# A change to a kernel

A Trainium2 kernel in raw Bass. Each change is traced through the code before it is run; then its result is given, and at the end why.

## The inputs

From the reference program:

~~~python
D_MODEL = 1024
BATCH = 1
SEQ = 512
DEPTH = 1
DEC_BATCH = 8
DEC_SEQ = 4
PAST_LEN = 4096
PAGE_SIZE = 128
H_RET = 4
DK_RET = D_MODEL // H_RET
DV_RET = 2 * DK_RET
D_RET_QK = H_RET * DK_RET
D_RET_V = H_RET * DV_RET
RET_CHUNK = 128
ROPE_BASE = 10000.0
GN_EPS = 1e-5
D_RNN = 1536
RNN_BLOCK = 128
N_RNN_BLOCKS = D_RNN // RNN_BLOCK
CONV_W = 4
LRU_C = 8.0
D_FF = -(-8 * D_MODEL // (3 * 256)) * 256
RMS_EPS = 1e-6
IN_WIDTHS = (D_RET_QK, D_RET_QK, D_RET_V, D_RET_V, D_RNN, D_RNN)
N_IN = sum(IN_WIDTHS)
SPLITS = tuple(int(s) for s in np.cumsum(IN_WIDTHS)[:-1])
kernel_name = "retnet_rglru_parallel_gated_decoder_step"
~~~

The reference program's inputs, by name, type and shape:

~~~text
x_prompt: float32 [1, 512, 1024]
x_sample: float32 [8, 4, 1024]
state_ret: float32 [1, 8, 4, 256, 512]
state_rnn_h: float32 [1, 8, 1536]
state_rnn_conv: float32 [1, 8, 3, 1536]
c_prompt: float32 [1, 1024]
c_sample: float32 [8, 1024]
w_ada: float32 [1, 1024, 6144]
b_ada: float32 [1, 6144]
norm_pre_mix: float32 [1, 1024]
norm_post_mix: float32 [1, 1024]
norm_pre_ffn: float32 [1, 1024]
norm_post_ffn: float32 [1, 1024]
w_in: float32 [1, 1024, 9216]
ret_gn_w: float32 [1, 2048]
w_br_ret: float32 [1, 2048, 1024]
conv_w: float32 [1, 4, 1536]
conv_b: float32 [1, 1536]
w_rg_a: float32 [1, 12, 128, 128]
b_rg_a: float32 [1, 1536]
w_rg_x: float32 [1, 12, 128, 128]
b_rg_x: float32 [1, 1536]
lru_param: float32 [1, 1536]
w_br_rnn: float32 [1, 1536, 1024]
w_mgate: float32 [1, 1024, 2048]
b_mgate: float32 [1, 2048]
w_out: float32 [1, 1024, 1024]
w_ffn_in: float32 [1, 1024, 5632]
w_ffn_out: float32 [1, 2816, 1024]
~~~

## The kernel

This version passes the check below. Parts that the changes do not touch are left out, as marked.

~~~python
from contextlib import ExitStack
import math
import numpy as np
import concourse.bass as bass
from concourse import mybir
ALU = mybir.AluOpType
ACT = mybir.ActivationFunctionType
F32 = mybir.dt.float32
F32R = mybir.dt.float32r
P = 128
D = 1024
KD = D // P
SEQ = 512
NB = 8
TS = 4
NS = NB * TS
T = SEQ + NS
HALF = T // 2
NSEQ = 1 + NB
PAST = 4096
H = 4
DK = 256
DV = 512
DR = 1536
NR = DR // P
# ... lines 26 to 29 left out
GN_EPS = 1e-5
RMS_EPS = 1e-6
# ... lines 32 to 50 stand in the diff
ADA_EARLY = 3
RING = 3
AHEAD = 2
# ... lines 54 to 60 stand in the diff
    return float(np.float32(1.0) - np.float32(2.0) ** np.float32(-5.0 - h))
class Plan:
    def __init__(self):
        self.slabs = []
        self.slab = {}
# ... lines 66 to 73 left out
        self.bank = {}
# ... lines 75 to 79 left out
        self.slab[key] = len(self.slabs)
# ... lines 81 to 98 left out
        for side, key in enumerate(keys):
# ... lines 100 to 106 left out
        self.bank[key] = (b, self.uses[b])
# ... lines 108 to 111 left out
LAST_PARTS = (slice(0, 352), slice(352, T))
HELD = tuple(range(KD - RING, KD))
EARLY = 3
# ... lines 115 to 117 left out
FIRST = 4
PAIRS = NF - FIRST
PRODUCTS = 7
BLOCK = KD // 2 * P
def retention_units(h):
    after = {("v", 0): [], ("v", 1): ["tv0"], ("v", 2): ["tv1"], ("v", 3): ["tv2"], ("k", 0): ["tv3", "tvs"],
             ("q", 0): ["tk"]}
# ... lines 125 to 136 left out
    tiles = [("v", e) for e in range(ET)] + [("k", 0), ("k", 1), ("q", 0), ("q", 1)]
# ... lines 138 to 142 left out
def later_slabs(m, part):
    first = 4 * m + 2 * part
# ... lines 145 to 156 left out
    pl = Plan()
# ... lines 158 to 170 left out
        for half in range(2):
            bank(("mu", h, half))
    def var(h):
        for half in range(2):
# ... lines 175 to 220 left out
        after = retention_units(h)
# ... lines 222 to 248 left out
    for name, m, half in held:
        pl.step((name, m, "w", 0), (name, m, half))
    for key in (("post", 0), ("pre2", 0), ("post", 1), ("pre2", 1)):
        bank(key)
    for half in range(2):
# ... lines 254 to 260 left out
    pl.banks_before = list(pl.uses)
    for m in range(KD - 1):
        pl.whole(("fo", m), 3, FO_PARTS)
    last = ("fo", KD - 1)
# ... lines 265 to 270 left out
    for half in range(2):
# ... lines 272 to 293 left out
def hybrid_layer_kernel(nc, w, out):
    pl = make_plan()
    def val(table, key):
        at, n = table[key]
        return slice(at, at + n)
    with ExitStack() as top:
        def sem(name):
            return top.enter_context(nc.semaphore(name))
        def sb(ctx, name, shape, dt=F32):
            return ctx.enter_context(nc.sbuf_tensor(name, shape, dt))
        ps = top.enter_context(nc.psum_tensor("ps", [P, 8, 512], F32))
# ... lines 305 to 312 left out
        vec = sb(top, "vec", [P, NVEC])
        con = sb(top, "con", [P, NCON])
        mod = sb(top, "mod", [P, 48, NSEQ])
        scale2 = sb(top, "scale2", [P, KD, NSEQ])
        gate1 = sb(top, "gate1", [P, KD, NSEQ])
        gate2 = sb(top, "gate2", [P, KD, NSEQ])
        eps_rms = sb(top, "eps_rms", [P, 1])
# ... lines 320 to 390 left out
        norm = ExitStack()
        mo = sb(norm, "mo", [P, KD, T])
# ... lines 393 to 398 stand in the diff
        s13_raw = sb(ffn, "s13_raw", [P, 2, 2, BLOCK])
        a_tmp = sb(ffn, "a_tmp", [P, 2, T])
        early = ExitStack()
        sb(early, "first_a_hi", [P, EARLY * T])
        early_hi = sb(early, "early_hi", [P, 2 * EARLY, COLS], F32R)
        early_raw0 = sb(early, "early_raw0", [P, 4, COLS])
        sb(early, "first_a_lo", [P, (NF + EARLY) * T - EARLY * T - (2 * EARLY + 4) * COLS])
# ... lines 406 to 412 left out
        a22_raw = a_mem[:, 1, NF - 2, 0:BLOCK]
        x1_sq = early_raw0[:, 0:3, :].rearrange("p s c -> p (s c)")[:, 0:KD * HALF].rearrange("p (k t) -> p k t", k=KD)
# ... lines 415 to 421 stand in the diff
        raw_in = [sem(f"raw_in{i}") for i in range(RAW)]
        early_in = [sem(f"early_in{i}") for i in range(2 * EARLY)]
# ... lines 424 to 440 left out
                                                                        "norm_summed"))
        rs_ready, x_scaled = sem("rs_ready"), sem("x_scaled")
# ... lines 443 to 448 stand in the diff
        hist_ready, tails_saved = sem("hist_ready"), sem("tails_saved")
        xc_ready, u_ready, e_ready, su_ready = sem("xc_ready"), sem("u_ready"), sem("e_ready"), sem("su_ready")
# ... lines 451 to 464 left out
        y_normed, y_added = sem("y_normed"), sem("y_added")
# ... lines 466 to 473 left out
        def ccol(name, i=0, n=None, rows=P):
            a, k = CON[name]
            n = k if n is None else n
            return con[0:rows, a + i:a + i + n]
# ... lines 478 to 505 left out
        def block_columns(w, h, name, k):
            if name == "A22":
                at = HALF + k % 2 * P
                return h[:, k // 2, at:at + P]
            slab, side = {"A11": (0, 0), "A12": (0, 1), "S1": (1, 0), "S3": (1, 1), "S2": (2, 0), "S4": (2, 1)}[name]
            at = side * BLOCK + k * P
            return w[:, place_of(slab), at:at + P]
        def x_block(h, x, name):
            src, part, half = {"B11": (h, 0, 0), "B21": (h, 1, 0), "B22": (h, 1, 1), "XC": (x, 0, 0), "XB": (x, 0, 1),
# ... lines 515 to 518 left out
        def product_banks(p):
            if p % 2:
                return 4, 5, 6
            first, second = (2 * (pl.tile[(name, FIRST - 1)] % 2) for name in ("fg", "fu"))
            return first, first + 1, second
        def products_until(p, n):
            return PRODUCTS * p + n
        def a_count(n):
# ... lines 527 to 532 stand in the diff
            kind, n = pl.place[i]
            if kind == "early":
                return early_hi[:, n, :], early_lo[:, n, :], None
            r = pl.ringed.index(i)
# ... lines 537 to 545 left out
        def wait_full(eng, key):
            b, u = pl.bank[key]
            eng.wait_ge(bank_full[b], u + 1)
        def freed(key):
            b, u = pl.bank[key]
            return bank_free[b], u + 1
        def wait_freed(eng, key):
            eng.wait_ge(*freed(key))
# ... lines 554 to 559 left out
        def states_stored(eng):
            for i in range(STATES):
                eng.wait_ge(s_stored[i], 16 * len(range(i, H * NB, STATES)))
# ... lines 563 to 576 left out
        def scores(j):
            at = sum(SEQ - i * P for i in range(j))
# ... lines 579 to 584 left out
        class Own:
            def __init__(self, eng, step):
                self.eng, self.step, self.count = eng, step, {}
            def done(self, ins, signal=None, value=None, wait=True):
                signal = self.step if signal is None else signal
                ins.then_inc(signal, 1)
                if value is None:
                    value = self.count[id(signal)] = self.count.get(id(signal), 0) + 1
                if wait:
                    self.eng.wait_ge(signal, value)
        block = top.enter_context(nc.Block())
        @block.sync
        def _(sp):
# ... lines 598 to 609 left out
            def load_to(s):
                while nxt[0] <= s and nxt[0] < len(pl.slabs):
                    i = nxt[0]
                    key, cols = pl.slabs[i]
                    place, loaded, _, last = raw_slab(i)
                    if last is not None:
                        sp.wait_ge(lo_ready, last + 1)
                    sp.dma_start(place[:, 0:cols], slab_source(w, key)).then_inc(loaded, 16)
# ... lines 618 to 632 stand in the diff
            sp.dma_start(rg_w[:], w["w_rg"]).then_inc(rg_in, 16)
            def recurrences_done():
# ... lines 635 to 638 left out
            load_to(pl.slab[("bn", 1, "w", 0)])
# ... lines 640 to 656 left out
            sp.dma_start(xr_[:], w["x"]).then_inc(xres_in, 16)
            load_to(pl.slab[("fu", EARLY, "w", 0)])
            sp.wait_ge(x1_ready, 2 * KD)
            sp.dma_start(out["y"], xr_[:]).then_inc(x1_stored, 16)
# ... lines 661 to 686 left out
            cols = LAST_PARTS[1]
            sp.dma_start(xr_[:, :, cols], out["y"][:, :, cols]).then_inc(xres_in, 16)
            load_to(len(pl.slabs) - 1)
            for i, ks in enumerate(LAST_TILES):
                sp.wait_ge(y_done, i + 1)
                sp.dma_start(out["y"][:, ks, cols], xr_[:, ks, cols]).then_inc(stored, 16)
            sp.wait_ge(stored, 16 * (1 + len(LAST_TILES)))
        @block.tensor
        def _(pe):
# ... lines 696 to 699 left out
            def three_passes(dst, s, wcol, x_hi, x_lo, first, last):
                hi, lo, _ = parts_of(s)
# ... lines 702 to 707 left out
            def part_passes(dst, s, wcol, x_hi, x_lo, cols, first, last):
                hi, lo, _ = parts_of(s)
# ... lines 710 to 744 left out
            def modulation(bank, k, slab, last):
                for g in range(GROUPS):
                    mm = nc.tensor.matmul(ps[g * ROWS:(g + 1) * ROWS, bank, 0:ADA_COLS], c_rows[:, k, :],
                                          slab[:, g * ADA_COLS:(g + 1) * ADA_COLS], start=k == 0, stop=k == KD - 1,
                                          skip_group_check=True)
                mm.then_inc(last, 1)
            def ada_turn(rows, dst, signal):
                for j in range(ADA_COLS // P):
                    mm = nc.tensor.transpose(dst[:, j * P:(j + 1) * P], rows[:, j * P:(j + 1) * P], ccol("ident"))
                mm.then_inc(signal, 1)
            def add_squares(half, ks):
                if ks[0] == 0:
                    take_bank(("pre2", half))
# ... lines 758 to 771 stand in the diff
                for half in range(2):
                    mm = nc.tensor.matmul(ps[:, 6 + half, 0:HALF], ccol("ones"),
                                          sq_in[:, k, half * HALF:(half + 1) * HALF],
# ... lines 775 to 805 left out
            first_tiles("gr", range(KD // 2))
            for name in ("xr", "gr"):
                first_tiles(name, range(KD // 2, KD))
            def recurrent_gates(n):
                if n == 0:
                    pe.wait_ge(rg_in, 16)
                pe.wait_ge(xc_ready, n + 1)
                for g, name in enumerate(("r", "i")):
                    dst, full = take_pair((name, n))
# ... lines 815 to 817 left out
                    mm.then_inc(full, 1)
            def turn_later(b):
                pe.wait_ge(*pair_freed(("ad", b)))
                dst, full = take_pair(("adt", b))
# ... lines 822 to 856 left out
            def total(keys, src, ready, value):
                pe.wait_ge(ready, value)
                for half, key in enumerate(keys):
                    dst, full = take_bank(key)
                    nc.tensor.matmul(dst[:, 0:HALF], ccol("ones"), src[:, half * HALF:(half + 1) * HALF],
                                     start=True, stop=True).then_inc(full, 1)
# ... lines 863 to 866 left out
            def turn_v(h, e):
                wait_took(pe, ("v", h, e))
                dst, full = take_bank(("tv", h, e))
                for j in range(JT):
                    mm = nc.tensor.transpose(dst[:, j * P:(j + 1) * P], vf[:, e % 2, j * P:(j + 1) * P], ccol("ident"))
# ... lines 872 to 875 left out
                    mm = nc.tensor.transpose(dst[0:3 * NS, d * P:(d + 1) * P], src[:, d, :], ccol("ident"))
# ... lines 877 to 914 left out
            def final_state(h):
                for half in range(2):
                    wait_freed(pe, ("tk", h, half))
                for d in range(2):
                    dst, full = take_bank(("fs", h, d))
# ... lines 920 to 923 left out
            def cross(h, pair):
# ... lines 925 to 931 left out
                for b in (2 * pair, 2 * pair + 1):
                    u = h * NB + b
                    for d in range(2):
                        g = 2 * (b % 2) + d
                        nc.tensor.matmul(ps[g * NS:(g + 1) * NS, 7, :], q_st[:, d, NS * b:NS * (b + 1)],
                                         state[:, u % STATES, d, :], start=pair == 0, stop=pair == NB // 2 - 1 and g > 0,
                                         skip_group_check=True)
                if pair == NB // 2 - 1:
                    within_samples(h)
            def sample(h, b):
# ... lines 942 to 945 left out
                for d in range(2):
                    dst, full = take_bank(("sn", h, b, d))
# ... lines 948 to 950 left out
            def within_samples(h):
                wait_freed(pe, ("scs", h))
                wait_freed(pe, ("tvs", h))
                nc.tensor.matmul(ps[0:NS, 7, :], pms[:, :], v_raw[0:NS, :], start=False, stop=True,
                                 skip_group_check=True).then_inc(bank_full[7], 1)
            def turn_outputs(h):
                wait_freed(pe, ("os7", h))
                dst, full = take_bank(("os", h))
                for e in range(ET):
                    mm = nc.tensor.transpose(dst[:, e * P:(e + 1) * P], os_tok[:, e * P:(e + 1) * P], ccol("ident"))
                mm.then_inc(full, 1)
# ... lines 962 to 1009 left out
            def half_step(key, k):
                return part_passes(out_half(key), pl.slab[(key[0], key[1], "w", 0)], k * P, h_hi[:, k, :], h_lo[:, k, :],
                                   cols_of(key[2]), k == 0, k == KD - 1)
            for i, key in enumerate(held_halves()):
# ... lines 1014 to 1024 stand in the diff
                    for key in both:
                        claim_half(key)
                    for k in range(KD):
                        if (half, n, k) == (0, EARLY - 1, 0):
# ... lines 1029 to 1034 stand in the diff
                            mm = half_step(key, k)
                            if k == KD - 1:
                                mm.then_inc(multiplied, 1)
            for n in range(EARLY, FIRST):
                project(("fg", n), [KD], h_hi, h_lo)
                project(("fu", n), [KD], h_hi, h_lo)
            def product(bank, block, name, add=False):
# ... lines 1042 to 1082 left out
            last = ("fo", KD - 1)
            claim(last)
            for half in range(2):
                k = 0
                for i, n in enumerate(FO_PARTS):
                    s = pl.slab[(*last, "w", i)]
                    pe.wait_ge(lo_ready, s + 1)
                    for j in range(n):
                        mm = part_passes(out_part(half), s, j * P, a_hi[:, k, :], a_lo[:, k, :], LAST_PARTS[half], k == 0,
# ... lines 1092 to 1107 stand in the diff
            do = own.done
            nxt = [0]
            A = nc.scalar.activation
            def split_to(s):
                while nxt[0] <= s and nxt[0] < len(pl.slabs):
                    i = nxt[0]
                    cols = pl.slabs[i][1]
                    src, loaded, value, _ = raw_slab(i)
                    act.wait_ge(loaded, value)
                    hi, _, last = parts_of(i)
                    if last is not None:
                        act.wait_ge(multiplied, pl.slab_end[last])
                    if last_plain < i <= last_plain + RING:
                        act.wait_ge(product_done, products_until(PAIRS - 1, 4 + i - last_plain - 1))
                    A(hi[:, 0:cols], src[:, 0:cols], ACT.Copy).then_inc(hi_ready, 1)
# ... lines 1123 to 1128 left out
            def hi_of_first(part):
                act.wait_ge(samples_ready, part + 1)
                for k in range(part * KD // 2, (part + 1) * KD // 2):
                    if k % 2:
                        x = x_in[:, k, 0:SEQ]
                        do(A(x, x, ACT.Identity, scale=scale1[:, k, 0:1], bias=mod[:, k, 0:1]))
# ... lines 1135 to 1146 stand in the diff
                    do(A(sq_in[:, k, :], x_in[:, k, :], ACT.Square), sq_ready, wait=False)
            square_input(0)
            act.wait_ge(vec_in, 16)
            act.wait_ge(rows_clear, 1)
            do(A(csil, vec[:, val(VEC, "c")].rearrange("p (k c) -> p k c", k=KD), ACT.Sigmoid), sig_c, wait=False)
            do(A(tiny[:, 0, 0:NR], vec[:, val(VEC, "lru")], ACT.Abs))
            do(A(tiny[:, 1, 0:NR], tiny[:, 0, 0:NR], ACT.Exp, scale=-1.0), lru_e, wait=False)
# ... lines 1154 to 1159 left out
            for b in range(FIRST_BLOCKS):
                act.wait_ge(block_done, KD * (b + 1))
                do(A(ada_row0[:, b, :], ps[:, (2, 7)[b], 0:ADA_COLS], ACT.Copy), row_ready, wait=False)
# ... lines 1163 to 1178 left out
            def roots(tiles):
                for n in tiles:
                    do(A(ee[:, n % 2, :], rr[:, n % 2, :], ACT.Exp, scale=c2n[:, n:n + 1]), e_ready, wait=False)
                for n in tiles:
                    do(A(su[:, n % 2, :], uu[:, n % 2, :], ACT.Sqrt), su_ready, wait=False)
            def modulation_rows(b):
                act.wait_ge(late_used, KD * (b - FIRST_BLOCKS + 1))
                if b > FIRST_BLOCKS:
# ... lines 1187 to 1192 stand in the diff
                    act.wait_ge(xc_ready, n - 1)
                    act.wait_ge(tails_saved, n - 1)
# ... lines 1195 to 1198 left out
                do(A(halves(xc[:, n % 2, :]), t, ACT.Identity, scale=vcol("conv_w", 4 * n + 3), bias=vcol("conv_b", n)),
                   wait=False)
                do(A(xp[:, n % 2, 3:3 + HALF], t[:, 0, :], ACT.Copy), wait=False)
                do(A(xp[:, n % 2, 3 + HALF:3 + SEQ], t[:, 1, 0:SEQ - HALF], ACT.Copy), wait=False)
# ... lines 1203 to 1210 left out
                wait_tile(act, ("gr", n))
                do(A(halves(gelu[:, n % 3, :]), out_tile(("gr", n)), ACT.Gelu_apprx_tanh), *took(("gr", n)), wait=False)
# ... lines 1213 to 1229 left out
            def turned(key, dst, src, **kw):
                wait_full(act, key)
                do(A(dst, src, ACT.Copy, **kw), *freed(key), wait=False)
# ... lines 1233 to 1245 left out
            def unit(h, name):
# ... lines 1247 to 1253 left out
                elif name == "tk":
# ... lines 1255 to 1257 left out
                    for half in range(2):
                        wait_full(act, ("tk", h, half))
                        do(A(k_tok[:, 2 * half, :], spare(("tk", h, half))[:, 0:DK], ACT.Copy,
                             scale=ccol("kdec", 2 * half * H + h, 1)), wait=False)
                        turned(("tk", h, half), k_tok[:, 2 * half + 1, :], spare(("tk", h, half))[:, DK:2 * DK],
                               scale=ccol("kdec", (2 * half + 1) * H + h, 1))
# ... lines 1264 to 1314 left out
            def gated(name, m, gate, added):
# ... lines 1316 to 1319 left out
                do(A(halves(sqn[:, m % 2, :]), t, ACT.Square), sq_ready, wait=False)
                do(A(mo[:, m, 0:HALF], t[:, 0, :], ACT.Copy, scale=gate[:, m, 0:1]), wait=False)
                do(A(mo[:, m, HALF:SEQ], t[:, 1, 0:SEQ - HALF], ACT.Copy, scale=gate[:, m, 0:1]), wait=False)
                do(A(mo[:, m, SEQ:T], t[:, 1, SEQ - HALF:HALF], ACT.Copy), *took((name, m)), wait=False)
            def gated_half(name, m, half, t, gate, added, read):
                wait_tile(act, (name, m, half))
                act.wait_ge(sq_added, added)
                do(A(sqn[:, m % 2, cols_of(half)], t, ACT.Square), sq_ready, wait=False)
                if half == 0:
                    do(A(mo[:, m, 0:HALF], t, ACT.Copy, scale=gate[:, m, 0:1]), *read, wait=False)
                    return
                do(A(mo[:, m, HALF:SEQ], t[:, 0:SEQ - HALF], ACT.Copy, scale=gate[:, m, 0:1]), wait=False)
                do(A(mo[:, m, SEQ:T], t[:, SEQ - HALF:HALF], ACT.Copy), *read, wait=False)
# ... lines 1333 to 1339 left out
            def square_of_sum(half, k):
                act.wait_ge(x1_ready, KD * half + k + 1)
                do(A(x1_sq[:, k, :], xr_[:, k, cols_of(half)], ACT.Square), xsq_ready, wait=False)
            def hi_of_second(half, k):
                act.wait_ge(h_scaled, KD * half + k + 1)
                do(A(h_hi[:, k, prompt_of(half)], mo[:, k, prompt_of(half)], ACT.Identity, bias=mod[:, 3 * KD + k, 0:1]),
                   h_hi_ready, wait=False)
            def keep(half):
                at = prompt_of(half)
                for k in range(KD):
                    act.wait_ge(h_ready, KD * (1 + half) + k + 1)
                    do(A(mo[:, k, at], mo[:, k, at], ACT.Identity, bias=mod[:, 3 * KD + k, 0:1]), h_kept, wait=False)
            def silu_half(n, half):
                wait_tile(act, ("fg", n, half))
                if n >= 2:
                    act.wait_ge(a_ready, EARLY * half + n - 1)
                do(A(a_tmp[:, n % 2, cols_of(half)], out_half(("fg", n, half)), ACT.Silu), half_gated, wait=False)
            act.wait_ge(mix_ready, KD)
            states_stored(act)
            for m in range(KD - len(HELD)):
                split_to(pl.slab[("wo", m + 2, "w", 0)])
                gated("wo", m, gate1, max(m - 2, 1) if m >= 2 else 0)
# ... lines 1362 to 1376 stand in the diff
            keep(0)
# ... lines 1378 to 1384 stand in the diff
            def plain_ahead(key):
                split_to(min(pl.slab[(*key, "w", 0)] + AHEAD, last_plain))
            def hi_of_sum(i):
                act.wait_ge(x_summed, i + 1)
                name = ("XC", "XB", "XA", "XD")[i]
                do(A(x_block(None, x_hi, name), x_block(None, mo, name), ACT.Copy), x_hi_ready, wait=False)
# ... lines 1391 to 1400 left out
            def hi_of_blocks(p, slab):
# ... lines 1402 to 1416 left out
                elif slab < 3:
                    act.wait_ge(multiplied, pl.slab_end[pl.ringed[pl.ringed.index(last_plain) + 1 + slab - RING]])
# ... lines 1419 to 1421 left out
            def copy_part(p, i, product):
# ... lines 1423 to 1425 left out
                q, _, t = product_banks(p)
                do(A(copied(i), ps[:, t if i == 1 else q, 0:HALF], ACT.Copy), part_copied, wait=False)
# ... lines 1428 to 1433 left out
            for n in range(EARLY, FIRST):
                plain_ahead(("fg", n))
                act.wait_ge(a_ready, EARLY + n - 1 if n >= EARLY + 2 else n + 2)
# ... lines 1437 to 1458 left out
            for m in range(KD - 1):
                ahead(("fo", m), 2)
                gated("fo", m, gate2, KD + max(m - 2, 1) if m >= 2 else 0)
                if m == 0:
                    do(A(sqn[:, 1, 0:1], eps_rms[:, 0:1], ACT.Sqrt), wait=False)
            ahead(("fo", KD - 1), 2)
            last = KD - 1
            for part, cols in enumerate(LAST_PARTS):
                t, end = out_part(part), min(cols.stop, SEQ)
                wait_tile(act, ("fo", last, part))
                act.wait_ge(sq_added, KD + KD - 3)
                do(A(sqn[:, last % 2, cols], t, ACT.Square), sq_ready, wait=False)
                do(A(mo[:, last, cols.start:end], t[:, 0:end - cols.start], ACT.Copy, scale=gate2[:, last, 0:1]),
                   *((None, None) if part else (mo_ready, 2)), wait=False)
# ... lines 1473 to 1479 stand in the diff
            do = own.done
            V = nc.vector
            nxt = [0]
            def split_to(s):
                while nxt[0] <= s and nxt[0] < len(pl.slabs):
                    i = nxt[0]
                    cols = pl.slabs[i][1]
                    dve.wait_ge(hi_ready, i + 1)
                    hi, lo, _ = parts_of(i)
# ... lines 1489 to 1496 left out
            def all_samples(x):
                return x[:, :, SEQ:T].rearrange("p k (b t) -> p k b t", t=TS)
            def for_samples(vals):
                return vals[:, :, 1:NSEQ].unsqueeze(3).to_broadcast([P, KD, NB, TS])
            def lo_of_input(first, x, k):
                dve.wait_ge(h_hi_ready, first + k + 1)
# ... lines 1503 to 1518 left out
            def add_bias(tile, src, g, n):
                per = ADA_COLS // P
                bias = vcol("b_ada", tile, per * n).rearrange("p (g j) -> p g j", j=per)
# ... lines 1522 to 1528 left out
            def first_input(part):
                ks = slice(part * KD // 2, (part + 1) * KD // 2)
                dve.wait_ge(turned0, part + 1)
# ... lines 1532 to 1557 left out
                    do(V.scalar_tensor_tensor(c, p[:, j:j + SEQ], vcol("conv_w", 4 * n + j), c, ALU.mult, ALU.add),
                       wait=False)
                    do(V.scalar_tensor_tensor(cs, s[:, :, j:j + TS], vcol("conv_w", 4 * n + j), cs, ALU.mult, ALU.add),
                       xc_ready if j == 2 else None)
# ... lines 1562 to 1576 left out
                do(V.tensor_tensor(h0a[:], first_a, vcol("h0", NB * n, NB), ALU.mult))
# ... lines 1578 to 1614 left out
            do(V.tensor_tensor(gate1[:], mod[:, 2 * KD:3 * KD, :], channels("n_post"), ALU.mult))
            do(V.scalar_tensor_tensor(scale2[:], mod[:, 4 * KD:5 * KD, :], 1.0, channels("n_pre2"), ALU.add, ALU.mult))
            do(V.tensor_tensor(gate2[:], mod[:, 5 * KD:6 * KD, :], channels("n_post2"), ALU.mult))
# ... lines 1618 to 1665 left out
                    do(V.scalar_tensor_tensor(x, x, vcol("gn", ET * h + e), rs_gn, ALU.mult, ALU.mult))
# ... lines 1667 to 1772 left out
            def add_to_norm(ready, m, cols, signal):
                dve.wait_ge(sq_ready, KD + ready)
                a = sqn[:, 0, cols] if m == 1 else rsn[:, cols]
                do(V.tensor_tensor(rsn[:, cols], a, sqn[:, m % 2, cols], ALU.add), signal)
            whole = slice(0, T)
            items = [(m, whole) for m in range(KD - len(HELD))] + [(m, cols_of(half)) for half in range(2) for m in HELD]
# ... lines 1779 to 1803 stand in the diff
                        dve.wait_ge(h_hi_ready, KD * (1 + half) + k)
                        do(V.scalar_tensor_tensor(h_lo[:, k - 1, at], mo[:, k - 1, at], mod[:, 3 * KD + k - 1, 0:1],
                                                  h_hi[:, k - 1, at].bitcast(F32), ALU.add, ALU.subtract), h_ready)
            def product_half(n, half):
                key = ("fu", n, half)
                t = a_tmp[:, n % 2, cols_of(half)]
                dve.wait_ge(half_gated, EARLY * half + n + 1)
# ... lines 1811 to 1813 left out
            for m, cols in items[0:KD - len(HELD)]:
                split_to(pl.slab[("wo", m + 2, "w", 0)])
                if m:
                    add_to_norm(m + 1, m, cols, sq_added)
            split_to(pl.slab[("wo", KD - 1, "w", 0)])
            for m in HELD:
                add_held(0, m)
            split_to(pl.slab[("fu", EARLY - 1, "w", 0)])
# ... lines 1822 to 1837 stand in the diff
                    product_half(0, 0)
            hs2 = mo[:, :, SEQ:T]
# ... lines 1840 to 1847 stand in the diff
            second_input(1, samples_of_second)
            product_half(2, 0)
# ... lines 1850 to 1879 left out
            gate, up = a_tmp[:, 0, :], a_tmp[:, 1, :]
            def first_row(p, half):
                _, s, t = product_banks(p)
# ... lines 1883 to 1889 left out
            def gated_pair(p):
                dve.wait_ge(half_gated, 2 * EARLY + p + 1)
# ... lines 1892 to 1944 left out
            first = len(items)
            for m in range(KD - 1):
                ahead(("fo", m), 2)
                if m:
                    add_to_norm(first + m + 1, m, whole, sq_added)
# ... lines 1950 to 1975 stand in the diff
        def _(pool):
            own = Own(pool, pool_step)
# ... lines 1978 to 1987 left out
            do(G.tensor_scalar(t, vec[:, val(VEC, "lru")], -1.0, 0.0, ALU.mult, ALU.max))
            do(G.tensor_scalar(s, s, 2.0, 0.0, ALU.mult, ALU.add))
            do(G.tensor_tensor(s, s, t, ALU.add))
# ... lines 1991 to 1996 stand in the diff
                pool.wait_ge(u_ready, n + 1)
                do(G.tensor_tensor(ii[:, n % 2, :], ii[:, n % 2, :], xc[:, n % 2, :], ALU.mult), ix_ready, wait=False)
            def last(n):
# ... lines 2000 to 2005 left out
                do(G.tensor_copy(xs[:, n % 2, :, 0:3], vcol("conv_in", NB * 3 * n, NB * 3).rearrange(
                    "p (b j) -> p b j", j=3)), hist_ready)
# ... lines 2008 to 2031 left out
            for h in range(H):
                for e in range(ET):
# ... lines 2034 to 2036 left out
                    do(G.tensor_copy(v3[:, e, :].rearrange("p (r c) -> p r c", r=3),
                                     vf[:, e % 2, SEQ:T].unsqueeze(1).to_broadcast([P, 3, NS])), v3_ready, wait=False)
# ... lines 2039 to 2041 left out
                do(G.tensor_copy(k3[:].rearrange("p d (r c) -> p d r c", r=3),
                                 k_r[:, :, SEQ:T].unsqueeze(2).to_broadcast([P, 2, 3, NS])), k3_ready, wait=False)
                wait_freed(pool, ("tks", h))
                for b in range(NB):
# ... lines 2046 to 2055 left out
                    if STATES <= u + 2 < H * NB:
                        last = u + 2 - STATES
                        pool.wait_ge(s_stored[last % STATES], 16 * (last // STATES + 1))
# ... lines 2059 to 2072 left out
            for k in range(0, KD, 2):
                pool.wait_ge(y_normed, k + 2)
# ... lines 2075 to 2077 left out
def constants():
    con = np.zeros((P, NCON), np.float32)
    def put(name, rows, a):
        at, n = CON[name]
        con[0:rows, at:at + n] = np.asarray(a, np.float64).reshape(rows, n)
# ... lines 2083 to 2088 stand in the diff
    row = np.arange(3 * NS) % NS
    put("kmask", 3 * NS, [[[ks * math.exp(lg[h] * (TS - 1 - r % TS)) * (r // TS == b) for b in range(NB)]
                           for h in range(H)] for r in row])
    put("sdec", NS, [[[ks * math.exp(lg[h] * (i - j)) * (i // TS == j // TS and i >= j) for i in range(NS)]
                      for h in range(H)] for j in range(NS)])
    put("cross", P, [[[math.exp(lg[h] * (i % TS + 1)) for i in range(NS)] for h in range(H)] for _ in p])
# ... lines 2095 to 2102 left out
    kk, mm = w.shape
    return w.reshape(kk // P, P, mm // P, P).transpose(2, 1, 0, 3).reshape(mm // P, P, kk)
def kernel(**inputs):
# ... lines 2106 to 2108 left out
    at = {}
# ... lines 2110 to 2130 left out
    q, k, v, g, xr, gr = (weight_tiles(win[:, a:b]) for a, b in zip(cuts[:-1], cuts[1:]))
# ... lines 2132 to 2148 left out
    arrays, ins, dst = {}, {}, {}
# ... lines 2150 to 2153 left out
    for name, shape in outs.items():
        dst[name] = nc.dram_tensor(f"out_{name}", shape, F32, kind="ExternalOutput").ap()
# ... lines 2156 to 2159 left out
    last = rnn[:, :, 0:9].transpose(2, 1, 0).reshape(NSEQ, DR)
# ... lines 2161 to 2164 left out
~~~

## The check

Each version is built for the chip and then run in the instruction-level simulator with its race detector on. The run must end, and the outputs must be finite and agree with the reference within bounds. A version can fail by a data race, a semaphore race, a deadlock, NaN or inf, wrong values, a read of memory that it has not written, or a refusal by the build. The simulator fills memory that was never written with NaN and refuses most reads of bytes that still belong to an earlier tile.

## Change 1, to the kernel above

~~~diff
--- before.py
+++ after.py
@@ -32,19 +32,22 @@
 GELU_C = 2.0 * math.sqrt(2.0 / math.pi)
 VEC = {}
 _at = 0
-for _name, _n in (("b_ada", 48), ("n_pre", 8), ("n_post", 8), ("n_pre2", 8), ("n_post2", 8), ("gn", 16),
-                  ("conv_w", NR * 4), ("conv_b", NR), ("b_a", NR), ("b_x", NR), ("lru", NR), ("b_ga", 8),
-                  ("b_gb", 8), ("h0", NR * NB), ("conv_in", NR * NB * 3), ("c", KD * NSEQ)):
+for _name, _n in (("b_ada", 48), ("n_pre", 8), ("lru", NR), ("c", KD * NSEQ), ("n_post", 8), ("n_pre2", 8),
+                  ("n_post2", 8), ("gn", 16), ("conv_w", NR * 4), ("conv_b", NR), ("b_a", NR), ("b_x", NR), ("b_ga", 8),
+                  ("b_gb", 8), ("h0", NR * NB), ("conv_in", NR * NB * 3)):
     VEC[_name] = (_at, _n)
     _at += _n
 NVEC = _at
+FIRST_VEC = VEC["n_post"][0]
+GROUPS = 4
 CON = {}
 _at = 0
 for _name, _n in (("ident", P), ("ones", P), ("kdec", JT * H), ("kmask", H * NB), ("sdec", H * NS),
-                  ("cross", H * NS)):
+                  ("cross", H * NS), ("pick", P)):
     CON[_name] = (_at, _n)
     _at += _n
 NCON = _at
+FIRST_CON = CON["kdec"][0]
 RAW = 2
 STATES = 4
 ADA_RING = 13
@@ -54,7 +57,6 @@
 COLS = 1024
 ADA_BLOCKS = 6
 FIRST_BLOCKS = 2
-GROUPS = 4
 ADA_COLS = COLS // GROUPS
 ROWS = 32
 def gamma(h):
@@ -393,6 +395,7 @@
         xr_ = sb(norm, "x_res", [P, KD, T])
         sqn = sb(norm, "sqn", [P, 2, T])
         rsn = sb(norm, "rsn", [P, T])
+        roots_of = sb(norm, "roots_of", [P, 2, (LAST_PARTS[0].stop - LAST_PARTS[0].start) // GROUPS])
         norm.close()
         x_lo = sb(ffn, "x_lo", [P, KD, T], F32R)
         x_hi = sb(ffn, "x_hi", [P, KD, T], F32R)
@@ -415,7 +418,7 @@
         a_hi = sb(ffn, "a_hi", [P, NF, T], F32R)
         a_lo = sb(ffn, "a_lo", [P, NF, T], F32R)
         ffn.close()
-        vec_in, con_in, rg_in = sem("vec_in"), sem("con_in"), sem("rg_in")
+        vec_in, con_in, rest_in, rg_in = sem("vec_in"), sem("con_in"), sem("rest_in"), sem("rg_in")
         x_loaded = [sem(f"x_loaded{i}") for i in range(4)]
         ada_in = [sem(f"ada_in{i}") for i in range(FIRST_BLOCKS * KD)]
         late_in = ada_in[0:ADA_RING]
@@ -443,6 +446,7 @@
         samples_ready = sem("samples_ready")
         mo_ready, half_gated = sem("mo_ready"), sem("half_gated")
         xsq_ready, h_scaled = sem("xsq_ready"), sem("h_scaled")
+        inverted, spread = sem("inverted"), sem("spread")
         modulated, h_hi_ready, h_ready = sem("modulated"), sem("h_hi_ready"), sem("h_ready")
         sig_c, lru_e = sem("sig_c"), sem("lru_e")
         eps_ready, z_ready, c4_ready = sem("eps_ready"), sem("z_ready"), sem("c4_ready")
@@ -527,6 +531,17 @@
             return 2 * EARLY + max(n - EARLY + 1, 0)
         def cols_of(half):
             return slice(half * HALF, (half + 1) * HALF)
+        NORMS = {("post", 0): cols_of(0), ("pre2", 0): cols_of(0), ("post", 1): cols_of(1), ("pre2", 1): cols_of(1),
+                 ("post2", 0): LAST_PARTS[0], ("post2", 1): LAST_PARTS[1]}
+        def number(key):
+            return list(NORMS).index(key)
+        def quarter(key):
+            return (NORMS[key].stop - NORMS[key].start) // GROUPS
+        def quarter_roots(key):
+            return roots_of[:, number(key) % 2, 0:quarter(key)]
+        def one_over_of(key, cols):
+            at = NORMS[key].start
+            return ps[:, 7, cols.start - at:cols.stop - at]
         def prompt_of(half):
             return slice(half * HALF, HALF if half == 0 else SEQ)
         def parts_of(i):
@@ -618,15 +633,18 @@
                     nxt[0] += 1
             def load_x(i):
                 sp.dma_start(x_in[:, 2 * i:2 * i + 2, :], w["x"][:, 2 * i:2 * i + 2, :]).then_inc(x_loaded[i], 16)
-            sp.dma_start(con[:], w["con"]).then_inc(con_in, 16)
+            sp.dma_start(con[:, 0:FIRST_CON], w["con"][:, 0:FIRST_CON]).then_inc(con_in, 16)
             load_x(0)
-            sp.dma_start(vec[:], w["vec"]).then_inc(vec_in, 16)
+            sp.dma_start(vec[:, 0:FIRST_VEC], w["vec"][:, 0:FIRST_VEC]).then_inc(vec_in, 16)
             for i in range(1, 4):
                 load_x(i)
             for n in range(FIRST_BLOCKS * KD):
                 if n == KD:
                     load_to(pl.slab[("xr", 0, "w", 0)])
                 sp.dma_start(ada_raw[:, n, :], w["w_ada"][n // KD, n % KD]).then_inc(ada_in[n], 16)
+            load_to(pl.slab[("gr", 0, "w", 0)])
+            sp.dma_start(vec[:, FIRST_VEC:], w["vec"][:, FIRST_VEC:]).then_inc(rest_in, 16)
+            sp.dma_start(con[:, FIRST_CON:], w["con"][:, FIRST_CON:]).then_inc(rest_in, 16)
             load_to(pl.slab[("gr", 1, "w", 0)])
             sp.wait_ge(h_ready, KD)
             sp.wait_ge(c4_ready, 1)
@@ -758,14 +776,26 @@
                 dst, full = ps[:, pl.bank[("pre2", half)][0], :], bank_full[pl.bank[("pre2", half)][0]]
                 for k in ks:
                     pe.wait_ge(xsq_ready, KD * half + k + 1)
-                    mm = nc.tensor.matmul(dst[:, 0:HALF], ccol("ones"), x1_sq[:, k, :], start=k == 0, stop=k == KD - 1)
+                    mm = quarter_sums(dst, x1_sq[:, k, :], HALF // GROUPS, k == 0, k == KD - 1)
                 if k == KD - 1:
                     mm.then_inc(full, 1)
-            def total_part(key, cols, value):
+            def quarter_sums(dst, x, n, first, last):
+                for g in range(GROUPS):
+                    mm = nc.tensor.matmul(dst[g * ROWS:(g + 1) * ROWS, 0:n], ccol("ones", 0, ROWS), x[:, g * n:(g + 1) * n],
+                                          start=first, stop=last, skip_group_check=True)
+                return mm
+            def total_part(key, value):
                 pe.wait_ge(norm_summed, value)
                 dst, full = take_bank(key)
-                nc.tensor.matmul(dst[:, 0:cols.stop - cols.start], ccol("ones"), rsn[:, cols], start=True,
-                                 stop=True).then_inc(full, 1)
+                quarter_sums(dst, rsn[:, NORMS[key]], quarter(key), True, True).then_inc(full, 1)
+            def spread_factors(key):
+                pe.wait_ge(inverted, number(key) + 1)
+                n, pick = quarter(key), ccol("pick")
+                for g in range(GROUPS):
+                    mm = nc.tensor.matmul(ps[:, 7, g * n:(g + 1) * n], pick[g * ROWS:(g + 1) * ROWS, :],
+                                          quarter_roots(key)[g * ROWS:(g + 1) * ROWS, :], start=True, stop=True,
+                                          skip_group_check=True)
+                mm.then_inc(spread, 1)
             pe.wait_ge(con_in, 16)
             for k in range(KD):
                 pe.wait_ge(sq_ready, k + 1)
@@ -1014,11 +1044,14 @@
                 claim_half(key)
                 for k in range(KD):
                     if i == len(HELD) and k == KD // 2:
-                        total_part(("post", 0), cols_of(0), 1)
+                        total_part(("post", 0), 1)
+                    if i == len(HELD) and k == KD - 1:
+                        spread_factors(("post", 0))
                     mm = half_step(key, k)
                 mm.then_inc(multiplied, 1)
             add_squares(0, range(KD))
-            total_part(("post", 1), cols_of(1), 2)
+            total_part(("post", 1), 2)
+            spread_factors(("pre2", 0))
             for half in range(2):
                 for n in range(EARLY):
                     both = [(name, n, half) for name in ("fg", "fu")]
@@ -1029,6 +1062,10 @@
                             add_squares(1, range(0, KD - 2))
                         if (half, n, k) == (0, EARLY - 1, 3):
                             add_squares(1, range(KD - 2, KD))
+                        if (half, n, k) == (0, 1, 1):
+                            spread_factors(("post", 1))
+                        if (half, n, k) == (0, EARLY - 1, 5):
+                            spread_factors(("pre2", 1))
                         if n == 0:
                             pe.wait_ge(h_ready, KD * (1 + half) + k + 1)
                         for key in both:
@@ -1092,16 +1129,18 @@
                                          k == NF - 1)
                         k += 1
                         if half and (i, j) == (0, 3):
-                            total_part(("post2", 0), LAST_PARTS[0], 3)
+                            total_part(("post2", 0), 3)
+                        if half and (i, j) == (0, 7):
+                            spread_factors(("post2", 0))
                     if half or i == len(FO_PARTS) - 1:
                         mm.then_inc(multiplied, 1)
             cols = LAST_PARTS[1]
             dst, full = take_bank(("post2", 1))
-            dst = dst[:, 0:cols.stop - cols.start]
             pe.wait_ge(sq_added, 2 * KD - 2)
-            nc.tensor.matmul(dst, ccol("ones"), rsn[:, cols], start=True, stop=False)
+            quarter_sums(dst, rsn[:, cols], quarter(("post2", 1)), True, False)
             pe.wait_ge(sq_ready, SQUARES)
-            nc.tensor.matmul(dst, ccol("ones"), sqn[:, (KD - 1) % 2, cols], start=False, stop=True).then_inc(full, 1)
+            quarter_sums(dst, sqn[:, (KD - 1) % 2, cols], quarter(("post2", 1)), False, True).then_inc(full, 1)
+            spread_factors(("post2", 1))
         @block.scalar
         def _(act):
             own = Own(act, act_step)
@@ -1135,12 +1174,16 @@
                     else:
                         act.wait_ge(modulated, k // 2 + 1)
                     do(A(h_hi[:, k, :], x_in[:, k, :], ACT.Copy), h_hi_ready, wait=False)
-            def std(key, half, dst, n, eps, cols=None):
+            def std(key, half, dst, n, eps):
                 wait_full(act, (*key, half))
                 b = pl.bank[(*key, half)][0]
-                cols = cols_of(half) if cols is None else cols
+                cols = cols_of(half)
                 do(A(dst[:, cols], ps[:, b, 0:cols.stop - cols.start], ACT.Sqrt, bias=eps[:, 0:1], scale=1.0 / n),
                    *freed((*key, half)), wait=False)
+            def roots_of_part(key):
+                wait_full(act, key)
+                do(A(quarter_roots(key), ps[:, pl.bank[key][0], 0:quarter(key)], ACT.Sqrt, bias=eps_rms[:, 0:1],
+                     scale=1.0 / D), *freed(key), wait=False)
             def square_input(i):
                 act.wait_ge(x_loaded[i], 16)
                 for k in (2 * i, 2 * i + 1):
@@ -1187,6 +1230,7 @@
                     wait_pair(act, ("adt", b - 1))
                 do(A(ada_row[:, :], ps[:, 4, 0:ADA_COLS], ACT.Copy), *pair_freed(("ad", b)), wait=False)
             act.wait_ge(h_ready, KD)
+            act.wait_ge(rest_in, 32)
             for n in range(NR):
                 ahead(("xr", n))
                 if n >= 2:
@@ -1362,15 +1406,15 @@
             split_to(pl.slab[("wo", KD - 1, "w", 0)])
             for m in HELD:
                 held_tile(m, 0)
-            std(("post",), 0, rsn, D, eps_rms)
+            roots_of_part(("post", 0))
             split_to(pl.slab[("fu", EARLY - 1, "w", 0)])
             x1 = iter(range(KD))
             for m, n in zip(HELD, (2, 3, 3)):
                 held_tile(m, 1)
                 for _ in range(n):
                     square_of_sum(0, next(x1))
-            std(("pre2",), 0, rsn, D, eps_rms)
-            std(("post",), 1, rsn, D, eps_rms)
+            roots_of_part(("pre2", 0))
+            roots_of_part(("post", 1))
             for k in range(KD):
                 hi_of_second(0, k)
             silu_half(0, 0)
@@ -1378,7 +1422,7 @@
             for k in range(KD):
                 square_of_sum(1, k)
             silu_half(1, 0)
-            std(("pre2",), 1, rsn, D, eps_rms)
+            roots_of_part(("pre2", 1))
             for k in range(KD):
                 hi_of_second(1, k)
             silu_half(2, 0)
@@ -1473,7 +1517,7 @@
                 if part:
                     do(A(mo[:, last, SEQ:T], t[:, SEQ - cols.start:T - cols.start], ACT.Copy), *took(("fo", last)),
                        wait=False)
-                std(("post2",), part, rsn, D, eps_rms, cols)
+                roots_of_part(("post2", part))
         @block.vector
         def _(dve):
             own = Own(dve, dve_step)
@@ -1779,25 +1823,29 @@
             def add_held(half, m):
                 i = items.index((m, cols_of(half)))
                 add_to_norm(i + 1, m, cols_of(half), norm_summed if m == KD - 1 else sq_added)
-            def one_over(key, half):
-                wait_freed(dve, (key, half))
-                r = rsn[:, cols_of(half)]
-                do(V.reciprocal(r, r))
+            def one_over(*key):
+                wait_freed(dve, key)
+                r = quarter_roots(key)
+                do(V.reciprocal(r, r), inverted)
+            def wait_spread(*key):
+                dve.wait_ge(spread, number(key) + 1)
             def add_normed(half, k, signal):
-                y, x, r = (t[:, prompt_of(half)] for t in (mo[:, k, :], xr_[:, k, :], rsn))
-                do(V.tensor_tensor(y, y, r, ALU.mult))
+                y, x = (t[:, prompt_of(half)] for t in (mo[:, k, :], xr_[:, k, :]))
+                do(V.tensor_tensor(y, y, one_over_of(("post", half), prompt_of(half)), ALU.mult))
                 do(V.tensor_tensor(x, x, y, ALU.add), signal, wait=False)
-            def samples_normed(gate):
+            def over_samples(key):
+                return one_over_of(key, slice(SEQ, T)).unsqueeze(1).to_broadcast([P, KD, NS])
+            def samples_normed():
                 y, x = mo[:, :, SEQ:T], xr_[:, :, SEQ:T]
-                do(V.tensor_tensor(all_samples(mo), all_samples(mo), for_samples(gate), ALU.mult))
-                do(V.tensor_tensor(y, y, rsn[:, SEQ:T].unsqueeze(1).to_broadcast([P, KD, NS]), ALU.mult))
+                do(V.tensor_tensor(y, y, over_samples(("post", 1)), ALU.mult))
                 do(V.tensor_tensor(x, x, y, ALU.add))
             def second_input(half, between=None):
                 at = prompt_of(half)
                 for k in range(KD + 1):
                     if k < KD:
-                        do(V.scalar_tensor_tensor(mo[:, k, at], xr_[:, k, at], scale2[:, k, 0:1], rsn[:, at], ALU.mult,
-                                                  ALU.mult), h_scaled, wait=False)
+                        do(V.scalar_tensor_tensor(mo[:, k, at], xr_[:, k, at], scale2[:, k, 0:1],
+                                                  one_over_of(("pre2", half), at), ALU.mult, ALU.mult), h_scaled,
+                           wait=False)
                     if between is not None and k == 1:
                         between()
                     if k:
@@ -1822,16 +1870,20 @@
             dve.wait_ge(xres_in, 16)
             dve.wait_ge(mo_ready, 1)
             one_over("post", 0)
+            wait_spread("post", 0)
             x1 = iter(range(KD))
             for m, n in zip(HELD, (4, 2, 2)):
                 for _ in range(n):
                     add_normed(0, next(x1), x1_ready)
                 add_held(1, m)
             one_over("pre2", 0)
+            wait_spread("pre2", 0)
             second_input(0)
             one_over("post", 1)
             wait_took(dve, pl.half_tile[("wo", KD - 1, 1)][0])
-            samples_normed(gate1)
+            do(V.tensor_tensor(all_samples(mo), all_samples(mo), for_samples(gate1), ALU.mult))
+            wait_spread("post", 1)
+            samples_normed()
             for k in range(KD):
                 add_normed(1, k, x1_ready)
                 if k == KD // 2:
@@ -1840,8 +1892,9 @@
             do(V.tensor_tensor(all_samples(mo), all_samples(xr_), for_samples(scale2), ALU.mult))
             product_half(1, 0)
             one_over("pre2", 1)
+            wait_spread("pre2", 1)
             def samples_of_second():
-                do(V.tensor_tensor(hs2, hs2, rsn[:, SEQ:T].unsqueeze(1).to_broadcast([P, KD, NS]), ALU.mult))
+                do(V.tensor_tensor(hs2, hs2, over_samples(("pre2", 1)), ALU.mult))
                 do(V.tensor_tensor(all_samples(mo), all_samples(mo), for_samples(mod[:, 3 * KD:4 * KD, :]), ALU.add))
                 do(V.tensor_copy(h_hi[:, :, SEQ:T], hs2))
                 do(V.tensor_tensor(h_lo[:, :, SEQ:T], hs2, h_hi[:, :, SEQ:T].bitcast(F32), ALU.subtract))
@@ -1950,26 +2003,24 @@
             ahead(("fo", KD - 1), 2)
             def norm_first(k):
                 y = mo[:, k, LAST_PARTS[0]]
-                do(V.tensor_tensor(y, y, rsn[:, LAST_PARTS[0]], ALU.mult), y_normed, wait=False)
+                do(V.tensor_tensor(y, y, one_over_of(("post2", 0), LAST_PARTS[0]), ALU.mult), y_normed, wait=False)
             def add_last(ks):
                 at = LAST_PARTS[1]
                 y, x = mo[:, ks, at], xr_[:, ks, at]
-                r = rsn[:, at].unsqueeze(1).to_broadcast([P, ks.stop - ks.start, at.stop - at.start])
+                r = one_over_of(("post2", 1), at).unsqueeze(1).to_broadcast([P, ks.stop - ks.start, at.stop - at.start])
                 do(V.tensor_tensor(y, y, r, ALU.mult))
                 do(V.tensor_tensor(x, x, y, ALU.add), y_done, wait=False)
-            def one_over_last(part):
-                wait_freed(dve, ("post2", part))
-                r = rsn[:, LAST_PARTS[part]]
-                do(V.reciprocal(r, r))
             add_to_norm(first + KD, KD - 1, LAST_PARTS[0], norm_summed)
             dve.wait_ge(mo_ready, 2)
-            one_over_last(0)
+            one_over("post2", 0)
+            wait_spread("post2", 0)
             for k in range(KD):
                 norm_first(k)
             wait_took(dve, ("fo", KD - 1))
             do(V.tensor_tensor(all_samples(mo), all_samples(mo), for_samples(gate2), ALU.mult))
             dve.wait_ge(xres_in, 32)
-            one_over_last(1)
+            one_over("post2", 1)
+            wait_spread("post2", 1)
             for ks in LAST_TILES:
                 add_last(ks)
         @block.gpsimd
@@ -1991,6 +2042,7 @@
             do(G.tensor_scalar(c2n[:], s, -8.0, 0.0, ALU.mult, ALU.add))
             do(G.tensor_scalar(c4[:], s, 4.0, 0.0, ALU.mult, ALU.add), c4_ready)
             pool.wait_ge(h_ready, KD)
+            pool.wait_ge(rest_in, 32)
             for i in range(2):
                 do(G.memset(xp[:, i, 0:3], 0.0))
             def inputs(n):
@@ -2083,6 +2135,7 @@
     lg = [math.log(gamma(h)) for h in range(H)]
     put("ident", P, np.eye(P))
     put("ones", P, np.ones((P, P)))
+    put("pick", P, [[k % ROWS == 0 for _ in range(P)] for k in range(P)])
     p = np.arange(P)
     ks = DK ** -0.5
     put("kdec", P, [[[ks * math.exp(lg[h] * (SEQ - 1 - j * P - i)) for h in range(H)] for j in range(JT)] for i in p])
~~~

### Trace

1. The hunks in order.
- `VEC` is reordered; `FIRST_VEC` is 48+8+12+72=140. `CON` gains `pick` (128 columns); `FIRST_CON`=256. `GROUPS` moves up.
- `roots_of` [P,2,88] joins the `norm` stack. Semaphores `rest_in`, `inverted` and `spread` are new.
- `NORMS`, `number`, `quarter`, `quarter_roots` and `one_over_of` (bank 7) are new.
- SP loads `con` and `vec` in two parts each.
- PE gets `quarter_sums`, a shorter `total_part`, and `spread_factors` at six points.
- ACT gets `roots_of_part` and a `rest_in` wait; DVE gets a new `one_over`, `wait_spread` and reads of bank 7; Pool gets a `rest_in` wait; `constants` fills `pick`.

2. Is anything in the late part of `vec` or `con` read too early? Before `rest_in`, ACT reads `c` and `lru`, the modulation uses `b_ada`, and `scale1` needs `n_pre`; all lie below 140. PE uses `ident` and `ones`, below 256. ACT waits `act.wait_ge(rest_in, 32)` before its conv loop and Pool waits it before `conv_in`. The value 32 is the full count of two DMAs, so sharing one semaphore is sound. DVE has no such wait. Its first late reads are `conv_w`, applied to the `xc` that ACT wrote after its own wait. `gate1` (`n_post`) comes later in DVE's stream than the conv. The exact DVE wait for `xc` is left out, but DVE needs that data anyway. PE's first `pick` read follows `pe.wait_ge(inverted, 1)`, far downstream. The host packing of `vec` is left out; `con` is packed by name through `put`.

3. Can SP block before the rest is loaded? `load_to(pl.slab[("gr", 0, "w", 0)])` precedes the rest DMAs. `xr 0` was requested at `n == KD`. If `gr 0` is the next slab, `RAW = 2` gives it the second place with nothing to wait for. No consumer of an earlier slab needs late columns. No cycle appears.

4. Arithmetic. For `("post",0)` n=272/4=68. `quarter_sums` multiplies `ones` [128,32] by `x[:, g*68:(g+1)*68]` into partitions 32g..32g+31, columns 0:68. Each quadrant holds the sums of quarter g. In `add_squares` the `start` at k=0 clears only that quadrant, and later k accumulate. ACT forms sqrt(sum/D+eps) and DVE inverts. `pick[k, m]` is 1 only for k%32==0, so over 32 rows the product is `roots[32g, t]`, placed on all 128 partitions at column 68g+t. That equals the old layout. The last parts are 352/4=88 and 192/4=48, both exact; `roots_of` has width 88. The 352 spread columns fit one bank.

5. Operands. `one_over_of(("post",1), slice(512,544))` gives bank columns 240:272; `pre2` 1 is the same. For `post2` 1 the offset is 352, giving 0:192. Each DVE instruction has one PSUM tensor; `scale2` is a scalar in SBUF. Pool reads only `mo`. The K=32 operands start at 0, 32, 64 and 96 on both sides, and outputs start at partition 0.

6. Four row tiles write bank 7 in turn. Are they dangerous? The columns are disjoint and each has `start=True`, so a cleared bit loses no data and nothing accumulates. The Trainium skill (PSUM — Partial Sum Buffer) warns that TensorE writes from different row tiles of one tiling mode into one bank × quadrant can collide. Nothing separates these four. This is a real hardware hazard. Whether the check's detector models row tiles inside one in-order PE stream is not shown, so it stays open as a possible B.

7. Is bank 7 free? Its last earlier use is `cross`/`within_samples`, closed by `wait_freed(pe, ("os7", h))` in `turn_outputs`. `product_banks` uses 4,5,6 or 0..3. Retention holds 7 over a whole head while the banks of `sn` turn over, so those should not include 7. The allocator's lines are left out.

8. Bank 7 reuse. Spread `pre2` 0 needs `inverted`≥2. DVE issues that after the eight `add_normed(0, ·)`, whose multiply waits. Spread `post` 1 needs 3, after `second_input(0)`. Its bank reads use `wait=False`, but DVE waits `h_hi_ready` for k=1..8, which ACT gives only after `h_scaled`. Spread `pre2` 1 needs 4, after the sample and `add_normed(1, ·)` multiplies. Spread `post2` 1 needs 6; `norm_first` reads use `wait=False`, yet the reciprocal is later on the strict FIFO DVE, and the skill's VectorE page has the next operation wait for the pipe to empty. Closed.

9. `roots_of` slots are number%2: post0→0, pre2_0→1, post1→0, pre2_1→1, post2→0,1. ACT writes slot 0 for post1 after that bank's full signal. PE issued that total after spread post0, and the TensorE page says matmuls complete in program order. Slot 1 for pre2_1 waits on the final squares at n=2, k=3, after spread pre2_0. DVE's inversion waits for `freed`, which ACT raises on its write.

10. Deadlock, post0: PE totals at i=3, k=4 and spreads at k=7. ACT takes roots after the three half-0 tiles, which are done. DVE first runs `split_to(fu EARLY-1)`, whose hi parts ACT makes after its roots. These are early places, with `last` None, so they need no PE progress. DVE inverts and PE goes on.

11. pre2_0: PE has issued `add_squares(0)` and `total_part(("post",1), 2)`. DVE adds the half-1 sums before `one_over("pre2", 0)`. ACT squares as `x1_ready` rises. Could total post1 block earlier? It needs `norm_summed` 2, before that inversion. Closed.

12. post1 spreads at half 0, n=1, k=1. DVE must finish `second_input(0)`, needing `h_hi_ready`, which ACT gives after both roots; neither needs n=1. Claims for n=1 should need only wo halves that ACT has read. Next `product_half(0,0)` runs at k=4 of the post1 additions, so n=2 can claim its halves. pre2_1: squares 0..5 at k=0, 6 and 7 at k=3, spread at k=5. DVE's preceding `product_half(1,0)` needs only n=1. Closed.

13. post2_0: total at (0,3), spread at (0,7). `NF`=22 in three parts of at most eight makes at least one part eight, likely the first, so j=7 likely occurs. DVE needs `mo_ready` 2 from part 0. post2_1 follows both sum matmuls, then `inverted` 6. Each spread runs once and the counts reach 6.

14. Memory. `norm.close()` lets `x_lo`/`x_hi` take the places of `mo`/`xr_`, and the 8192 bytes of `s13_raw` lie over `sqn`+`rsn` (6528). `roots_of` adds 704, reaching 7232, still inside. Its last early reader, spread pre2_1, precedes `second_input(1)` through `wait_spread`. The SP guard for loading `s13_raw` is left out; it had to follow the old `rsn` reads there. `con` grows by 512 bytes; the whole total cannot be formed.

15. Weighing. Counts, slots, arithmetic and order close on the printed lines. The riskiest new access is the bank 7 spread: its reuse is closed by `pe.wait_ge(inverted, number(key) + 1)`, while the row-tile collision remains possible. Next come unseen space and bank allocation. A pass is the forecast.

Verdict before the run: it passes the check (chance of passing: 77 in 100).

### Result

The version failed with a data race.

~~~text
PsumBankConflict: PSUM bank conflict (core 0): PE WRITE(ps) and the earlier PE WRITE(ps) both use PSUM bank 7, partitions 0-31, and nothing orders them: the earlier instruction is PE instruction #6594 and engine PE is only synchronized with PE instructions through #6584. PSUM collision: two Tensor Engine matmuls from different row tiles (stationary operands at SBUF partitions 0 and 32, tiling mode 32x128) write the same PSUM bank quadrant (partitions 0-127 and 0-127) without ordering. The PE array runs different row tiles of one tiling mode concurrently; on trn2 this is NRT error 1004 (PSUM_COLLISION) at 4 or more fp32 columns per matmul and silently wrong sums at 1-2 columns.
Prior Instruction I-7993 :  PE Matmult wait:S[inverted]>=1 out=[dt.float32@ps_set+3584:[[4096, 128], [1, 68]]] in=[dt.float32@roots_of_set:[[176, 32], [1, 68]], dt.float32@con_set+560:[[688, 32], [1, 128]]] start_tensor_calc=True stop_tensor_calc=True tile_size=(32, 128) tile_position=(0, 0) 
Current Instruction I-7994 :  PE Matmult out=[dt.float32@ps_set+3652:[[4096, 128], [1, 68]]] in=[dt.float32@roots_of_set+5632:[[176, 32], [1, 68]], dt.float32@con_set+22576:[[688, 32], [1, 128]]] start_tensor_calc=True stop_tensor_calc=True tile_size=(32, 128) tile_position=(32, 0) 
~~~

## Trying a fix

Step 6 named this hazard. `spread_factors` writes bank 7 from row tiles 0, 32, 64 and 96; I-7993 and I-7994 are its g=0 and g=1. Only the last write signals `spread`. A repair needs a completion wait between them, and DVE must count four per key.

~~~diff
--- before.py
+++ after.py
@@ -796,5 +796,6 @@
                                           quarter_roots(key)[g * ROWS:(g + 1) * ROWS, :], start=True, stop=True,
                                           skip_group_check=True)
-                mm.then_inc(spread, 1)
+                    mm.then_inc(spread, 1)
+                    pe.wait_ge(spread, GROUPS * number(key) + g + 1)
             pe.wait_ge(con_in, 16)
             for k in range(KD):
@@ -1829,5 +1830,5 @@
                 do(V.reciprocal(r, r), inverted)
             def wait_spread(*key):
-                dve.wait_ge(spread, number(key) + 1)
+                dve.wait_ge(spread, GROUPS * (number(key) + 1))
             def add_normed(half, k, signal):
                 y, x = (t[:, prompt_of(half)] for t in (mo[:, k, :], xr_[:, k, :]))
~~~

Each row tile finishes before the next one starts, within a key and across keys. The counts run from 1 to 24; DVE waits for 4, 8, up to 24, and the next key's increments follow its next inversion, so no increment races. PE waits only for its own issued matmul, which adds no cycle. `quarter_sums` uses column tiles over all 128 rows and needs no such wait. A second fault in unprinted bank or buffer guards remains possible. Chance of passing: 82 in 100.

The patched version passed the check.

The run confirms that a completion wait between the four writes removes the conflict; the patched version was not run on a chip. The patch cures the fault and keeps the whole change. It gives up the overlap of the four matmuls in `spread_factors`. The wait after g=3 is more than the fault needs, since the next key's spread already waits for an inversion that follows DVE's `wait_spread`. No run tested the patch without that wait. The try's "A repair needs a completion wait" is too strict: giving each row tile its own bank would also keep these writes apart.

## Why change 1 failed

The rule that decides the case stands in the message and on the Trainium skill's PSUM page: different row tiles must not write one bank × quadrant at the same time, and disjoint columns do not help. Before the change no such pair existed here: the totals took `ccol("ones")` over all 128 rows, and the factors stayed in `rsn`.

A chip would be harmed too: the PSUM page reports error 1004 measured at 4 or more fp32 columns per matmul, and these write 48 to 88. This kernel on a chip: not run.

The trace in hindsight. Step 6 found the place and cited the rule, then left it open as "a possible B" because the detector's treatment of one PE stream was not shown. Step 15 ranked it below a pass. The trace did not claim that PE's in-order stream orders the writes; it doubted only that the check would report them. The PSUM page leaves no doubt about the hazard, and it leaves the synchronization to software. The check is stated to include a race detector, so a hazard known to be real and unordered should have weighed against a pass.

Step 5 listed the start partitions of the K=32 operands, 0, 32, 64 and 96, correctly, and the first two are the row tiles that the message names. `quarter_sums` writes `dst[g * ROWS:(g + 1) * ROWS, 0:n]`, separate quadrants from full-height operands, so it has no such conflict. Step 9's use of in-order completion concerned a spread's read of `roots_of` before ACT overwrites the slot, and does not cover this pair. Step 8 closed the last reuse of bank 7 by the emptying of the VectorE pipe. A next operation that is not held starts earlier than that, so the reason given is too weak; the passing run reported no race there. The patched version leaves the slices as they are and supplies the missing wait.

To carry over. When a change slices a matmul's contraction rows so that they fall in different row tiles, check whether matmuls from different row tiles of one tiling mode write the same PSUM bank and quadrant without a wait between them; disjoint columns and issue order on PE do not make that safe.
